# A change to a kernel

A Trainium2 kernel in Tile. Each change is traced through the code before it is run; then its result is given, and at the end why.

## The inputs

From the reference program:

~~~python
D_MODEL = 1024
BATCH = 1
SEQ = 256
DEPTH = 2
N_HEADS = 8
KV_HEADS = 2
GROUP = N_HEADS // KV_HEADS
HEAD_DIM = 64
Q_DIM = N_HEADS * HEAD_DIM
KV_DIM = KV_HEADS * HEAD_DIM
WINDOW = 128
BLOCK = 128
NUM_BUCKETS = 32
MAX_DISTANCE = 128
CONV_DIM = 512
CONV_WIDTH = 31
N_BRANCHES = 2
GATE_DIM = N_BRANCHES * D_MODEL
IN_DIM = Q_DIM + 2 * KV_DIM + 2 * CONV_DIM + GATE_DIM
D_FF = 2816
PLE_DIM = 256
NEG_INF = -1e9
kernel_name = "hybrid_gated_swa_conformer_encoder"
_drawn_inputs = setup_inputs
def setup_inputs(seed: int = 0) -> dict:
    key = jax.random.key(seed)
    ks = jax.random.split(key, 26)
    f32 = jnp.float32
    def w(k, shape, fan_in):
        return jax.random.normal(k, shape, f32) * (fan_in ** -0.5)
    def gain(k, shape):
        return 1.0 + 0.02 * jax.random.normal(k, shape, f32)
    L, D = DEPTH, D_MODEL
    return {
        "x": jax.random.normal(ks[0], (BATCH, SEQ, D), f32),
        "p": jax.random.normal(ks[1], (DEPTH, BATCH, SEQ, PLE_DIM), f32),
        "rel_bias": 0.1 * jax.random.normal(ks[2], (NUM_BUCKETS, N_HEADS), f32),
        "norm_ffn1": gain(ks[3], (L, D)),
        "w_ffn1_in": w(ks[4], (L, D, 2 * D_FF), D),
        "w_ffn1_out": w(ks[5], (L, D_FF, D), D_FF),
        "norm_mix": gain(ks[6], (L, D)),
        "w_in": w(ks[7], (L, D, IN_DIM), D),
        "q_norm": gain(ks[8], (L, HEAD_DIM)),
        "k_norm": gain(ks[9], (L, HEAD_DIM)),
        "sink": 0.5 * jax.random.normal(ks[10], (L, N_HEADS), f32),
        "conv_w": w(ks[11], (L, CONV_WIDTH, CONV_DIM), CONV_WIDTH),
        "conv_b": 0.02 * jax.random.normal(ks[12], (L, CONV_DIM), f32),
        "conv_ln_g": gain(ks[13], (L, CONV_DIM)),
        "conv_ln_b": 0.02 * jax.random.normal(ks[14], (L, CONV_DIM), f32),
        "w_attn_out": w(ks[15], (L, Q_DIM, D), Q_DIM),
        "w_conv_out": w(ks[16], (L, CONV_DIM, D), CONV_DIM),
        "w_o": w(ks[17], (L, D, D), D),
        "norm_ffn2": gain(ks[18], (L, D)),
        "w_ffn2_in": w(ks[19], (L, D, 2 * D_FF), D),
        "w_ffn2_out": w(ks[20], (L, D_FF, D), D_FF),
        "norm_pe": gain(ks[21], (L, D)),
        "w_pe_gate": w(ks[22], (L, D, D), D),
        "w_pe_proj": w(ks[23], (L, PLE_DIM, D), PLE_DIM),
    }
def setup_inputs(seed=0):
    import zlib
    import numpy as np
    out = dict(_drawn_inputs(seed))
    spreads = {}
    factors = {'rel_bias': 8.0,
     'norm_ffn1': 5.686,
     'norm_mix': 6.101,
     'q_norm': 8.0,
     'k_norm': 8.0,
     'sink': 8.0,
     'conv_b': 14.215,
     'conv_ln_g': 18.909,
     'conv_ln_b': 24.563,
     'norm_ffn2': 6.232,
     'norm_pe': 64.0}
    for name, (base, spread) in spreads.items():
        noise = np.random.default_rng([zlib.crc32(name.encode()), seed]).standard_normal(out[name].shape)
        drawn = base * np.exp(spread * noise) if base else spread * noise
        out[name] = __import__('jax').numpy.asarray(drawn.astype(out[name].dtype))
    for name, factor in factors.items():
        out[name] = (out[name] * factor).astype(out[name].dtype)
    return out
~~~

## The kernel

This version passes the check below. Parts that the changes do not touch are left out, as marked.

~~~python
import math
from contextlib import ExitStack
import concourse.bass as bass
import concourse.tile as tile
from concourse import mybir
from concourse.masks import make_identity
from concourse._compat import with_exitstack
F32 = mybir.dt.float32
F32R = mybir.dt.float32r
AF = mybir.ActivationFunctionType
ALU = mybir.AluOpType
AX = mybir.AxisListType
P = 128
T = 256
NT = T // P
D = 1024
KD = D // P
L = 2
FF = 2816
KF = FF // P
HD = 64
QD = 512
CD = 512
KC = CD // P
TAPS = 31
PAD = TAPS // 2
GROUP = 4
NH = 8
PLE = 256
NREL = 512
NEG = -1e9
N = 512
LOOK = 6
RAW_BUFS = 4
BACKGROUND = 800
WEIGHTS_LAG = 100
ATTN = 7
W_BUFS = 7
DOWN_TAIL = 3
class Weights:
    def __init__(self, tc, raw_pool, w_pool):
        self.tc, self.nc = tc, tc.nc
        self.raw_pool, self.w_pool = raw_pool, w_pool
        self.units, self.specs = [], []
        self.raw, self.ready, self.held, self.hooks = {}, {}, {}, []
        self.next_load = self.next_prep = self.next_get = 0
        self.rest, self.pin, self.lag = 0, None, 0
# ... lines 48 to 61 left out
    def prep_upto(self, i):
        nc = self.nc
        while self.next_prep <= min(i, len(self.specs) - 1):
# ... lines 65 to 68 left out
            lo = self.w_pool.tile([P, 2 * N], F32R, name="w_lo")
            hv = hi[:, : k * n].rearrange("p (k n) -> p k n", n=n)
            lv = lo[:, : k * n].rearrange("p (k n) -> p k n", n=n)
            for u, k0, s0, d0, w in pieces:
                src = self.raw[u][:, k0 : k0 + k, s0 : s0 + w]
                parts = (
# ... lines 75 to 88 left out
    def later(self, n, fn):
        self.hooks.append((self.next_get + n - 1, fn))
    def finish(self):
        for _, fn in self.hooks:
            fn()
        self.hooks = []
# ... lines 95 to 97 left out
        self.hooks = [h for h in self.hooks if h[0] > i]
        for fn in due:
# ... lines 100 to 107 left out
def encoder_kernel(ctx: ExitStack, tc: tile.TileContext, a: dict, out: bass.AP):
    nc = tc.nc
    PS = bass.MemoryType.PSUM
    const = ctx.enter_context(tc.tile_pool(name="const", bufs=1))
    raw_pool = ctx.enter_context(tc.tile_pool(name="raw_pool", bufs=RAW_BUFS))
    w_pool = ctx.enter_context(tc.tile_pool(name="w_pool", bufs=W_BUFS))
    xp = ctx.enter_context(tc.tile_pool(name="xp", bufs=1))
    tmp = ctx.enter_context(tc.tile_pool(name="tmp", bufs=2))
    dram = ctx.enter_context(tc.tile_pool(name="dram", bufs=1, space=bass.MemoryType.DRAM))
    accp = ctx.enter_context(tc.tile_pool(name="accp", bufs=3, space=PS))
    trp = ctx.enter_context(tc.tile_pool(name="trp", bufs=2, space=PS))
    def acc_tile(name):
        return accp.tile([P, NT, N], F32, name=name, tag="acc")
    def tr_tile(name):
        return trp.tile([P, N], F32, name=name, tag="tr")
    def tok(t):
        return slice(t * P, (t + 1) * P)
    def cols(c):
        return slice(c * N, (c + 1) * N)
    ident = const.tile([P, P], F32, name="ident")
# ... lines 128 to 143 stand in the diff
            if name in ("q_norm", "k_norm"):
                for hf in range(2):
                    load(tile_[r0 : r0 + L, hf * HD : (hf + 1) * HD], a[name])
                r0 += L
                continue
# ... lines 149 to 163 stand in the diff
    def rows_of(w, k0, k, c0, n):
        return w[k0 * P : (k0 + k) * P, c0 : c0 + n].rearrange("(k p) n -> p k n", p=P)
    def block(w, k0, k, c0):
        u = ws.unit(k, N, [(whole, rows_of(w, k0, k, c0, N))])
        for i in range(0, k, 2):
# ... lines 169 to 175 stand in the diff
            ])
            for i in range(0, k, 2):
                ws.spec(2, N, [(u, i, 0, 0, N)])
    def ffn_specs(w_in, w_out, quick=False):
        for j in range(KF // 2):
            twin(w_in, j * 256, FF + j * 256, quick and j == 0)
        for c in range(2):
            for k0 in range(0, KF, 4):
                block(w_out, k0, min(4, KF - k0), c * N)
    def mix_specs(l):
# ... lines 186 to 197 stand in the diff
                block(w, k0, 4, g0 + c * N)
        w = a["w_attn_out"][l]
        for c in range(2):
            src = w[:, cols(c)].rearrange("(v c p) n -> v p c n", v=2, p=HD)
            u = ws.unit(KC, N, [
                (lambda v: v[0:HD], src[0]),
                (lambda v: v[HD : 2 * HD], src[1]),
            ])
            for i in range(0, KC, 2):
                ws.spec(2, N, [(u, i, 0, 0, N)])
        for c in range(2):
            block(a["w_conv_out"][l], 0, KC, c * N)
        for c in range(2):
            for k0 in (0, 4):
# ... lines 212 to 227 stand in the diff
    nc.gpsimd.memset(eps5, 1e-5)
    def pcol(name, l, k):
        c0, n = col[name]
        return par[:, c0 + l * n + k : c0 + l * n + k + 1]
    def parts(pool, k, name, **kw):
        return (
            pool.tile([P, k, T], F32R, name=name + "h", **{n: (v + "h" if n == "tag" else v) for n, v in kw.items()}),
            pool.tile([P, k, T], F32R, name=name + "l", **{n: (v + "l" if n == "tag" else v) for n, v in kw.items()}),
        )
    def mm3(ps, x, kx, t, w, k, first, last):
        (xh, xl), (wh, wl) = x, w
        xh, xl = xh[:, kx, tok(t)], xl[:, kx, tok(t)]
        nc.tensor.matmul(ps, xh, wh[:, k, :], start=first, stop=False)
        nc.tensor.matmul(ps, xh, wl[:, k, :], start=False, stop=False)
        nc.tensor.matmul(ps, xl, wh[:, k, :], start=False, stop=last)
    pending = []
# ... lines 244 to 252 stand in the diff
                held.append((w, done, k))
            else:
                for i in range(k):
                    for t in range(NT):
                        mm3(acc[:, t, :n], x, done + i, t, w, i, done + i == 0, done + i == n_k - 1)
            if done == 0:
                flush()
            done += k
        for t in range(NT):
            for w, k0, k in held:
                for i in range(k):
                    mm3(acc[:, t, :n], x, k0 + i, t, w, i, k0 + i == 0, k0 + i == n_k - 1)
            if held and after:
                after(t)
    def split(dst, src):
# ... lines 268 to 299 stand in the diff
            nc.gpsimd.tensor_scalar(out=m, in0=m, scalar1=1e-6, scalar2=None, op0=ALU.add)
            self.r = tmp.tile([P, NT], F32, name="r_x")
            nc.scalar.activation(out=self.r, in_=m, func=AF.Sqrt)
            nc.vector.reciprocal(out=self.r, in_=self.r)
            newton(self.r, m, NT)
            self.eps = tmp.tile([P, NT], F32, name="eps_x")
# ... lines 306 to 330 stand in the diff
            load(cw_ld[:, l, :], a["conv_w"][l].rearrange("t (c p) -> (t c) p", p=P))
        onehot = hp.tile([33, NREL], F32, name="onehot")
        load(onehot, a["onehot"])
        rb = const.tile([33, NH], F32, name="rb")
        nc.gpsimd.memset(rb[32:33, :], NEG)
        load(rb[0:32, :], a["rel_bias"])
        sink = const.tile([P, L * NH], F32, name="sink")
        load(sink, a["sink"].rearrange("l h -> (l h)").partition_broadcast(P))
# ... lines 339 to 345 stand in the diff
        for l in range(L):
            ps = tr_tile("ps_cw")
            nc.tensor.transpose(ps[:, : TAPS * KC], cw_ld[:, l, :], ident[: TAPS * KC, : TAPS * KC])
            nc.scalar.copy(out=cw[:, l].rearrange("p t c -> p (t c)"), in_=ps[:, : TAPS * KC])
        late["cw"] = cw
        kg = const.tile([P, L], F32, name="kg")
        cq, ck = col["q_norm"][0], col["k_norm"][0]
        nc.vector.scalar_tensor_tensor(
            out=kg, in0=par[:, cq : cq + L], scalar=HD ** -0.5, in1=par[:, ck : ck + L], op0=ALU.mult, op1=ALU.mult
        )
        late["kg"] = kg
        ps = tr_tile("ps_rb")
# ... lines 358 to 371 stand in the diff
            def evac():
                hh = tmp.tile([P, NT, 256], F32, name="hh")
                for t in range(NT):
                    sg = tmp.tile([P, 256], F32, name="sg")
                    nc.scalar.activation(out=sg, in_=acc[:, t, :256], func=AF.Silu, scale=x.rt(t))
                    nc.vector.scalar_tensor_tensor(
                        out=hh[:, t, :], in0=acc[:, t, 256:], scalar=x.rt(t), in1=sg, op0=ALU.mult, op1=ALU.mult
                    )
                def turn_h():
                    ps = tr_tile("ps_h").rearrange("p (f t) -> p f t", f=2)
                    for f in range(2):
                        for t in range(NT):
# ... lines 384 to 390 stand in the diff
                hooks[j]()
            gate_up(j)
        nm = nxt()
        def add(t, c, acc):
            xs = x_tok[:, t, cols(c)]
            nc.vector.scalar_tensor_tensor(out=xs, in0=acc[:, t, :], scalar=0.5, in1=xs, op0=ALU.mult, op1=ALU.add)
        return update(nm, KF, h, add, DOWN_TAIL)
    def update(nm, n_k, x, add, tail):
        turns = []
# ... lines 400 to 413 left out
    def mix(l, st, nxt):
        u = st.x
        cw, kg, bias, sink = (late[n] for n in ("cw", "kg", "bias", "sink"))
        with tc.tile_pool(name="mix_pool", bufs=1) as mp:
            cpad = mp.tile([P, KC, T + 2 * PAD], F32, name="cpad", tag="cpad")
            nc.gpsimd.memset(cpad[:, :, 0:PAD], 0.0)
            nc.gpsimd.memset(cpad[:, :, PAD + T :], 0.0)
            y = mp.tile([P, KC, T], F32, name="y")
            background = tc.cur_priority + BACKGROUND
            ws.lag = WEIGHTS_LAG
# ... lines 424 to 430 stand in the diff
                else:
                    nc.vector.scalar_tensor_tensor(
                        out=y[:, i, :], in0=src, scalar=w, in1=y[:, i, :], op0=ALU.mult, op1=ALU.add
                    )
            def conv_in(i):
                acc = acc_tile("ps_c")
                def evac():
                    cc = tmp.tile([P, NT, 256], F32, name="hh")
                    for t in range(NT):
                        sg = tmp.tile([P, 256], F32, name="sg")
# ... lines 441 to 444 left out
                    def turn_c():
                        ps = tr_tile("ps_ct").rearrange("p (f t) -> p f t", f=2)
# ... lines 447 to 451 left out
                        for t in range(TAPS):
                            for f in range(2):
                                tc.cur_priority = background + KC * t + i + f
                                tap(i + f, t)
                        tc.cur_priority = p0
                    ws.later(1, turn_c)
# ... lines 458 to 463 stand in the diff
            def head_norms(ps, heads):
                n = 2 * heads
                ms = tmp.tile([P, n], F32, name="ms", tag=f"ms{n}", bufs=1)
                r = tmp.tile([P, n], F32, name="rh", tag=f"rh{n}", bufs=1)
                for t in range(2):
# ... lines 469 to 474 left out
                for t in range(2):
                    s = slice(t * heads, (t + 1) * heads)
                    nc.gpsimd.tensor_scalar(
                        out=ms[:, s], in0=ms[:, s], scalar1=st.eps[:, t : t + 1], scalar2=None, op0=ALU.add
                    )
                nc.scalar.activation(out=r, in_=ms, func=AF.Sqrt)
                nc.vector.reciprocal(out=r, in_=r)
                newton(r, ms, n)
                return r
            def keys_values():
                acc = acc_tile("ps_kv")
                def evac():
                    for t in range(2):
                        nc.scalar.activation(out=vt[:, t, :], in_=acc[:, t, P : 2 * P], func=AF.Copy, scale=st.rt(t))
                    rk = head_norms(acc, 2)
                    for t in range(2):
                        for h in range(2):
                            s = slice(h * HD, (h + 1) * HD)
                            nc.scalar.activation(
                                out=kn[:, t, s], in_=acc[:, t, s], func=AF.Copy,
                                scale=rk[:, 2 * t + h : 2 * t + h + 1],
                            )
                    ws.later(5, turn_k)
                def turn_k():
                    pt = tr_tile("ps_kt")
                    for t in range(2):
                        nc.tensor.transpose(pt[:, t * P : (t + 1) * P], kn[:, t, :], ident)
                    nc.scalar.activation(out=kT, in_=pt[:, :T], func=AF.Copy, scale=kg[:, l : l + 1])
                chunk(acc, KD, u, n=256)
                pending.append(evac)
            keys_values()
            qn = mp.tile([P, 2, GROUP, 2, HD], F32, name="qn", tag="sqq")
            qT = mp.tile([P, GROUP, T], F32, name="qT", tag="qT")
            def queries():
                acc = acc_tile("ps_q")
                def evac():
                    rq = head_norms(acc, NH)
                    for t in range(2):
                        for h in range(NH):
                            nc.scalar.activation(
                                out=qn[:, t, h % GROUP, h // GROUP, :], in_=acc[:, t, h * HD : (h + 1) * HD],
                                func=AF.Copy, scale=rq[:, t * NH + h : t * NH + h + 1],
                            )
                    ws.later(4, turn_q)
                def turn_q():
                    for c in range(0, GROUP, 2):
                        pt = tr_tile("ps_qt").rearrange("p (c t) -> p c t", c=2)
                        for i in range(2):
                            for t in range(2):
# ... lines 524 to 530 stand in the diff
            o = (
                mp.tile([P, GROUP, T], F32R, name="o_h"),
                mp.tile([P, GROUP, T], F32R, name="o_l"),
            )
            sc = {}
            o_ps = {}
            def scores(qb, v):
                ps = acc_tile("ps_s").rearrange("p b (c k) -> p (b c) k", c=2)
# ... lines 539 to 547 left out
                nm = tmp.tile([P, GROUP], F32, name="nm")
                for c in range(GROUP):
                    hd = l * NH + v * GROUP + c
                    nc.vector.tensor_tensor_reduce(
                        out=s[:, c, :], in0=ps[:, c, :], in1=bias[:, v * GROUP + c, off : off + T],
                        scale=1.0, scalar=sink[:, hd : hd + 1], op0=ALU.add, op1=ALU.max,
# ... lines 554 to 571 left out
            def attend(qb, v):
                s = sc.pop((qb, v))
                ps = acc_tile("ps_pt").rearrange("p b (c q) -> p b c q", c=GROUP)
                for b in range(2):
                    for c in range(GROUP):
                        nc.tensor.transpose(ps[:, b, c, :], s[:, c, b * P : (b + 1) * P], ident)
                pT = mp.tile([P, 2, GROUP * P], F32, name="pTs", tag="pTs", bufs=2)
                nc.scalar.copy(out=pT, in_=ps.rearrange("p b c q -> p b (c q)"))
                sc[qb, v] = pT
            def gather(qb, v):
                pT = sc.pop((qb, v))
                if v == 0:
                    o_ps[qb] = tr_tile("ps_o")
                for b in range(2):
                    nc.tensor.matmul(
                        o_ps[qb][v * HD : (v + 1) * HD, :],
                        vt[:, b, v * HD : (v + 1) * HD], pT[:, b, :],
                        start=b == 0, stop=b == 1,
# ... lines 590 to 596 stand in the diff
                (5, lambda: gather(0, 0)), (6, lambda: scores(1, 1)), (7, lambda: gather(0, 1)),
                (8, lambda: attend(1, 0)), (10, lambda: attend(1, 1)), (10, lambda: gather(1, 0)),
# ... lines 599 to 605 stand in the diff
                def evac():
                    for t in range(NT):
                        nc.scalar.activation(out=g[:, t, cols(c)], in_=acc[:, t, :], func=AF.Copy, scale=st.rt(t))
                chunk(acc, KD, u)
                pending.append(evac)
# ... lines 611 to 616 left out
            def attn_out(c):
                acc = acc_tile("ps_ao")
                def evac():
                    for t in range(NT):
                        gs = g[:, t, cols(c)]
# ... lines 622 to 665 stand in the diff
                [mp.tile([P, KC, T], F32R, name=f"ym_l{i}", tag="pTs", bufs=2) for i in range(2)],
            )
            class Halves:
                def __init__(self, tiles):
                    self.tiles = tiles
                def __getitem__(self, key):
                    p, k, t = key
                    return self.tiles[k // KC][p, k % KC, t]
            turns = []
            def merge(t, c, acc):
                gs = g[:, t, cols(2 + c)]
# ... lines 677 to 683 stand in the diff
            for c in range(2):
                acc = acc_tile("ps_co")
                chunk(acc, KC, yp, 2 if c else 0, after=lambda t: urgent(t, 1, acc))
                if c == 0:
                    pending.append(lambda acc=acc: [merge(t, 0, acc) for t in range(NT)])
# ... lines 689 to 691 left out
            def add(t, c, acc):
                xs = x_tok[:, t, cols(c)]
                nc.vector.tensor_tensor(out=xs, in0=acc[:, t, :], in1=xs, op=ALU.add)
            ws.lag = 0
            return update(nxt(), KD, (Halves(ym[0]), Halves(ym[1])), add, 2)
    def embed(l, st, nxt):
        pl = late.pop("pT")
# ... lines 699 to 730 stand in the diff
            return None
        turns.pop(0)()
        ws.later(2, turns.pop(0))
        nm.finish()
        return nm
    def embed_load(l):
        p_ld = tmp.tile([P, 2, PLE], F32, name="p_ld", tag="hh")
        tc.keep_in_program_order(nc.sync.dma_start(p_ld, a["p"][l, 0].rearrange("(t p) e -> p t e", p=P)))
        late["p_ld"] = p_ld
    def embed_input(hp):
        p_ld = late.pop("p_ld")
        pT = parts(hp, 2, "pT")
        ps = tr_tile("ps_pl").rearrange("p (e t) -> p e t", t=T)
        for e in range(2):
            for t in range(2):
                nc.tensor.transpose(ps[:, e, tok(t)], p_ld[:, t, e * P : (e + 1) * P], ident)
        split(pT, ps)
# ... lines 748 to 767 stand in the diff
    rel = np.arange(NREL) - 255
    n = np.abs(rel)
    nf = np.maximum(n, 1).astype(np.float32)
    large = 8 + (np.log(nf / np.float32(8)) / np.float32(math.log(16)) * np.float32(8)).astype(np.int32)
    bucket = np.where(rel > 0, 16, 0) + np.where(n < 8, n, np.minimum(large, 15))
# ... lines 773 to 795 left out
~~~

## The check

Each version is built for the chip and then run in the instruction-level simulator with its race detector on. The run must end, and the outputs must be finite and agree with the reference within bounds. A version can fail by a data race, a semaphore race, a deadlock, NaN or inf, wrong values, a read of memory that it has not written, or a refusal by the build. The simulator fills memory that was never written with NaN and refuses most reads of bytes that still belong to an earlier tile. Tile gives a tile its slot at its first write; tiles of one tag take their slots in the order in which the code first writes them, while other ready work may be reordered; a deadlock over slots is found when the kernel is built.

## Change 1, to the kernel above

~~~diff
--- before.py
+++ after.py
@@ -128,16 +128,11 @@
     make_identity(nc, ident)
     x_tok = xp.tile([P, NT, D], F32, name="x_tok")
     xv = a["x"][0].rearrange("(t p) d -> p t d", p=P)
-    gains = {}
-    def load_gain(key, row, queue):
-        g = xp.tile([P, D], F32, name="gain", tag="gain")
-        tc.keep_in_program_order(queue.dma_start(g, row.partition_broadcast(P)))
-        gains[key] = g
-    nc.sync.dma_start(x_tok[:, 0, :], xv[:, 0, :])
-    load_gain(("norm_ffn1", 0), a["norm_ffn1"][0], nc.scalar)
-    nc.sync.dma_start(x_tok[:, 1, :], xv[:, 1, :])
+    for i in range(4):
+        q = slice(i * 256, (i + 1) * 256)
+        nc.scalar.dma_start(x_tok[:, :, q], xv[:, :, q])
     col = {}
-    par = const.tile([P, 32], F32, name="par")
+    par = const.tile([P, 96], F32, name="par")
     def load_params(tile_, rows, load):
         r0 = 0
         for name in rows:
@@ -149,15 +144,18 @@
             n = a[name].shape[1] // P
             load(tile_[r0 : r0 + L * n, :], a[name].rearrange("l (k p) -> (l k) p", p=P))
             r0 += L * n
-    def place_params(tile_, rows):
+    def place_params(tile_, rows, c0):
         r0 = 0
         for name in rows:
             n = 1 if name in ("q_norm", "k_norm") else a[name].shape[1] // P
-            col[name] = (r0, n)
+            col[name] = (c0 + r0, n)
             r0 += L * n
         ps = tr_tile("ps_par")
         nc.tensor.transpose(ps[:, :r0], tile_[:r0, :], ident[:r0, :r0])
-        nc.scalar.copy(out=par[:, :r0], in_=ps[:, :r0])
+        nc.scalar.copy(out=par[:, c0 : c0 + r0], in_=ps[:, :r0])
+        return c0 + r0
+    rows_first = const.tile([L * KD, P], F32, name="rows_first")
+    load_params(rows_first, ("norm_ffn1",), nc.sync.dma_start)
     ws = Weights(tc, raw_pool, w_pool)
     def whole(v):
         return v
@@ -169,7 +167,7 @@
             ws.spec(2, N, [(u, i, 0, 0, N)])
     def twin(w, c0, c1, quick=False):
         h = N // 2
-        for k0, k in ((0, 2), (2, 2), (4, 4)) if quick else ((0, 4), (4, 4)):
+        for k0, k in ((0, 2), (2, 2), (4, 2), (6, 2)) if quick else ((0, 4), (4, 4)):
             u = ws.unit(k, N, [
                 (lambda v: v[:, :, :h], rows_of(w, k0, k, c0, h)),
                 (lambda v: v[:, :, h:], rows_of(w, k0, k, c1, h)),
@@ -186,12 +184,12 @@
         w = a["w_in"][l]
         c0 = QD + 2 * P
         twin(w, c0, c0 + CD)
+        twin(w, c0 + 256, c0 + CD + 256)
         ukv = ws.unit(KD, 256, [(whole, rows_of(w, 0, KD, QD, 256))])
         for i in range(2):
             ws.spec(KC, 256, [(ukv, i * KC, 0, 0, 256)])
         for k0 in (0, 4):
             block(w, k0, 4, 0)
-        twin(w, c0 + 256, c0 + CD + 256)
         g0 = QD + 2 * P + 2 * CD
         for c in range(4):
             for k0 in (0, 4):
@@ -212,16 +210,14 @@
                 block(a["w_o"][l], k0, 4, c * N)
     def pe_specs(l):
         for c in range(2):
-            block(a["w_pe_proj"][l], 0, 2, c * N)
             for k0 in (0, 4):
                 block(a["w_pe_gate"][l], k0, 4, c * N)
+            block(a["w_pe_proj"][l], 0, 2, c * N)
     for l in range(L):
         ffn_specs(a["w_ffn1_in"][l], a["w_ffn1_out"][l], quick=l == 0)
         mix_specs(l)
         ffn_specs(a["w_ffn2_in"][l], a["w_ffn2_out"][l])
         pe_specs(l)
-    ones_c = const.tile([P, P], F32, name="ones_c")
-    nc.gpsimd.memset(ones_c, 1.0 / CD)
     eps6 = const.tile([P, 1], F32, name="eps6")
     nc.gpsimd.memset(eps6, 1e-6)
     eps5 = const.tile([P, 1], F32, name="eps5")
@@ -244,9 +240,11 @@
     def flush():
         while pending:
             pending.pop(0)()
-    def chunk(acc, n_k, x, tail=0, n=N, after=None):
+    def chunk(acc, n_k, x, tail=0, n=N, after=None, before=None):
         done, held = 0, []
         while done < n_k:
+            if before:
+                before(done)
             w = ws.get()
             k = w[0].shape[1]
             if n_k - done <= 2 * tail:
@@ -268,32 +266,49 @@
         hi, lo = dst
         nc.scalar.copy(out=hi, in_=src)
         nc.vector.tensor_tensor(out=lo, in0=src, in1=hi.bitcast(F32), op=ALU.subtract)
-    def turn(x, k0, t, src):
-        ps = tr_tile("ps_x").rearrange("p (f q) -> p f q", q=P)
-        for f in range(4):
-            nc.tensor.transpose(ps[:, f, :], src[:, f * P : (f + 1) * P], ident)
-        split([h[:, k0 : k0 + 4, tok(t)] for h in x], ps)
+    def turn(x, k0, ts, src, gain=None):
+        n = 4 // len(ts)
+        ps = tr_tile("ps_x")
+        v = ps.rearrange("p (f q) -> p f q", f=n)
+        for f in range(n):
+            for i, t in enumerate(ts):
+                nc.tensor.transpose(
+                    v[:, f, i * P : (i + 1) * P], src[:, t, (k0 + f) * P : (k0 + f + 1) * P], ident
+                )
+        if gain is not None:
+            name, l = gain
+            c = col[name][0] + l * KD + k0
+            xg = tmp.tile([P, N], F32, name="xg", tag="row", bufs=3)
+            xv_ = xg.rearrange("p (f q) -> p f q", f=n)
+            g_ = par[:, c : c + n].unsqueeze(2).broadcast_to([P, n, N // n])
+            nc.vector.tensor_tensor(out=xv_, in0=v, in1=g_, op=ALU.mult)
+            v = xv_
+        q = slice(ts[0] * P, (ts[-1] + 1) * P)
+        split([h[:, k0 : k0 + n, q] for h in x], v)
     def newton(r, v, n):
         t = tmp.tile([P, n], F32, name="nwt", tag=f"nwt{n}")
         nc.gpsimd.tensor_tensor(out=t, in0=r, in1=r, op=ALU.mult)
         nc.gpsimd.tensor_tensor(out=t, in0=t, in1=v, op=ALU.mult)
         nc.gpsimd.tensor_scalar(out=t, in0=t, scalar1=-0.5, scalar2=1.5, op0=ALU.mult, op1=ALU.add)
         nc.gpsimd.tensor_tensor(out=r, in0=r, in1=t, op=ALU.mult)
+    def with_urgency(fn):
+        with tc.high_priority(offset=300):
+            fn()
     def table(func):
         tc.keep_in_program_order(nc.scalar.preload_act_table(func))
     class Norm:
         def __init__(self, x, gain):
-            self.x, self.gain = x, gains.pop(gain)
+            self.x, self.gain = x, gain
             self.ss = tmp.tile([P, NT, 2], F32, name="ss")
-        def scale(self, t, c):
-            xg = tmp.tile([P, N], F32, name="xg", tag="row", bufs=3)
-            nc.vector.tensor_tensor(out=xg, in0=x_tok[:, t, cols(c)], in1=self.gain[:, cols(c)], op=ALU.mult)
+        def square(self, t, c):
             junk = tmp.tile([P, N], F32, name="sqj", tag="row", bufs=3)
             nc.scalar.activation(
                 out=junk, in_=x_tok[:, t, cols(c)], func=AF.Square, scale=D ** -0.5,
                 accum_out=self.ss[:, t, c : c + 1],
             )
-            return lambda: turn(self.x, c * KC, t, xg)
+        def scale(self, t, c):
+            self.square(t, c)
+            return lambda: turn(self.x, c * KC, [t], x_tok, self.gain)
         def finish(self):
             m = tmp.tile([P, NT], F32, name="ms_x")
             nc.gpsimd.tensor_tensor(out=m, in0=self.ss[:, :, 0], in1=self.ss[:, :, 1], op=ALU.add)
@@ -306,25 +321,23 @@
             nc.gpsimd.tensor_scalar(out=self.eps, in0=m, scalar1=1e-6, scalar2=None, op0=ALU.mult)
         def rt(self, t):
             return self.r[:, t : t + 1]
-    def residual(nm, evac):
-        def after(c, acc):
-            def fn(t):
-                with tc.high_priority(offset=200):
-                    evac(t, c, acc)
-                    return nm.scale(t, c)
-            return fn
-        return after
     cur = Norm(parts(xp, KD, "x0", tag="xa"), ("norm_ffn1", 0))
-    for t in range(NT):
-        for c in range(2):
-            cur.scale(t, c)()
-    cur.finish()
+    n_par = place_params(rows_first, ("norm_ffn1",), 0)
+    def first(done):
+        turn(cur.x, done, [0, 1], x_tok, cur.gain)
+        ws.rest = max(0, LOOK - 1 - done // 2)
+        if done == KD - 2:
+            for t in range(NT):
+                for c in range(2):
+                    cur.square(t, c)
+            cur.finish()
+            ws.rest = 0
     late = {}
-    rows_late = ("conv_b", "conv_ln_g", "conv_ln_b", "q_norm", "k_norm")
+    rows_late = ("norm_mix", "norm_ffn2", "norm_pe", "conv_b", "conv_ln_g", "conv_ln_b", "q_norm", "k_norm")
     def late_loads(hp):
         def load(dst, src):
             tc.keep_in_program_order(nc.sync.dma_start(dst, src))
-        rows = hp.tile([32, P], F32, name="rows_late")
+        rows = hp.tile([80, P], F32, name="rows_late")
         load_params(rows, rows_late, load)
         cw_ld = hp.tile([TAPS * KC, L, P], F32, name="cw_ld")
         for l in range(L):
@@ -339,7 +352,7 @@
         late["sink"] = sink
         late["ld"] = rows, cw_ld, onehot, rb
     def late_params():
-        place_params(late["ld"][0], rows_late)
+        place_params(late["ld"][0], rows_late, n_par)
     def late_tables(hp):
         rows, cw_ld, onehot, rb = late.pop("ld")
         cw = const.tile([P, L, TAPS, KC], F32, name="cw")
@@ -358,14 +371,18 @@
         nc.tensor.matmul(ps[:NH, :NREL], rb, onehot, start=True, stop=True)
         tb = hp.tile([NH, NREL], F32, name="tb")
         nc.vector.tensor_copy(tb, ps[:NH, :NREL])
-        tb_d = dram.tile([P, NH, NREL], F32, name="tb_d")
-        nc.gpsimd.dma_start(tb_d.rearrange("q h m -> h q m"), tb.unsqueeze(1).broadcast_to([NH, P, NREL]))
+        late["tb"] = tb
+    def late_write():
+        tb_d = dram.tile([NH, NREL], F32, name="tb_d")
+        tc.keep_in_program_order(nc.sync.dma_start(tb_d, late.pop("tb")))
+        late["tb_d"] = tb_d
+    def late_bias():
         bias = const.tile([P, NH, 3 * P], F32, name="bias")
-        base = tb_d[:, :, :]
-        skew = bass.AP(base.tensor, base.offset + P - 1, [[NH * NREL - 1, P], [NREL, NH], [1, 3 * P]])
-        nc.gpsimd.dma_start(bias, skew)
+        base = late.pop("tb_d")[:, :]
+        skew = bass.AP(base.tensor, base.offset, [[1, P], [NREL, NH], [1, 3 * P]])
+        tc.keep_in_program_order(nc.sync.dma_start(bias, skew))
         late["bias"] = bias
-    def ffn(hp, l, x, nxt, hooks):
+    def ffn(hp, l, x, nxt, hooks, start=None):
         h = parts(hp, KF, "h")
         def gate_up(j):
             acc = acc_tile("ps_gu")
@@ -384,7 +401,7 @@
                             nc.tensor.transpose(ps[:, f, tok(t)], hh[:, t, f * P : (f + 1) * P], ident)
                     split([p[:, 2 * j : 2 * j + 2, :] for p in h], ps)
                 ws.later(2, turn_h)
-            chunk(acc, KD, x.x)
+            chunk(acc, KD, x.x, before=start if j == 0 else None)
             pending.append(evac)
         for j in range(KF // 2):
             if j in hooks:
@@ -424,7 +441,16 @@
             def tap(i, t):
                 src = cpad[:, i, t : t + T]
                 w = cw[:, l, t, i : i + 1]
-                if t == 0:
+                if i == 0:
+                    if t == 0:
+                        nc.gpsimd.tensor_scalar(
+                            out=y[:, i, :], in0=src, scalar1=w, scalar2=pcol("conv_b", l, i), op0=ALU.mult, op1=ALU.add
+                        )
+                        return
+                    part = tmp.tile([P, T], F32, name="part")
+                    nc.gpsimd.tensor_scalar(out=part, in0=src, scalar1=w, scalar2=None, op0=ALU.mult)
+                    nc.gpsimd.tensor_tensor(out=y[:, i, :], in0=part, in1=y[:, i, :], op=ALU.add)
+                elif t == 0:
                     nc.vector.tensor_scalar(
                         out=y[:, i, :], in0=src, scalar1=w, scalar2=pcol("conv_b", l, i), op0=ALU.mult, op1=ALU.add
                     )
@@ -458,6 +484,7 @@
                 chunk(acc, KD, u)
                 pending.append(evac)
             conv_in(0)
+            conv_in(2)
             vt = mp.tile([P, 2, P], F32, name="vt")
             kn = mp.tile([P, 2, P], F32, name="kn")
             kT = mp.tile([P, T], F32, name="kT")
@@ -524,7 +551,10 @@
                                 nc.tensor.transpose(
                                     pt[:, i, t * P : (t + 1) * P], qn[:, t, c + i].rearrange("p v d -> p (v d)"), ident
                                 )
-                        nc.scalar.copy(out=qT[:, c : c + 2, :], in_=pt)
+                        nc.scalar.copy(
+                            out=qT[:, c : c + 2, :].rearrange("p c (t q) -> p (c t) q", q=P),
+                            in_=pt.rearrange("p c (t q) -> p (c t) q", q=P)[:, :, ::-1],
+                        )
                 chunk(acc, KD, u)
                 pending.append(evac)
             queries()
@@ -590,7 +620,7 @@
                     )
                 if v == 1:
                     ov = o_ps.pop(qb).rearrange("p (c q) -> p c q", c=GROUP)
-                    split([p[:, :, tok(qb)] for p in o], ov)
+                    split([p[:, :, tok(qb)] for p in o], ov[:, :, ::-1])
             for at, fn in (
                 (0, lambda: scores(0, 0)), (1, lambda: scores(0, 1)),
                 (3, lambda: attend(0, 0)), (4, lambda: scores(1, 0)), (5, lambda: attend(0, 1)),
@@ -599,7 +629,6 @@
                 (12, lambda: gather(1, 1)),
             ):
                 ws.later(at + ATTN, fn)
-            conv_in(2)
             g = mp.tile([P, NT, 4 * N], F32, name="g")
             def gates(c):
                 acc = acc_tile("ps_g")
@@ -622,44 +651,44 @@
                         nc.vector.tensor_tensor(out=gs, in0=acc[:, t, :], in1=gs, op=ALU.mult)
                 chunk(acc, KC, o)
                 pending.append(evac)
-            ysq = mp.tile([P, KC, T], F32, name="ysq", tag="sqq")
             yp = (
                 mp.tile([P, KC, T], F32R, name="y_h", tag="sqq"),
                 mp.tile([P, KC, T], F32R, name="y_l", tag="qT"),
             )
-            def two(r):
-                return r.unsqueeze(1).broadcast_to([P, 2, T])
-            def ln_mean():
-                ps = tr_tile("ps_mu")
-                for i in range(KC):
-                    nc.tensor.matmul(ps[:, :T], ones_c, y[:, i, :], start=i == 0, stop=i == KC - 1)
+            yn = mp.tile([P, NT, N], F32, name="yn", tag="pTs", bufs=2)
+            def ln_by_token():
+                for t in range(NT):
+                    ps = tr_tile("ps_yt")
+                    for i in range(KC):
+                        nc.tensor.transpose(ps[:, i * P : (i + 1) * P], y[:, i, tok(t)], ident)
+                    six = tmp.tile([P, 6], F32, name="six")
+                    nc.vector.bn_stats(out=six, in_=ps)
+                    mv = tmp.tile([P, 2], F32, name="mv")
+                    nc.vector.bn_aggr(out=mv, in_=six)
+                    rs = tmp.tile([P, 1], F32, name="rs")
+                    nc.scalar.activation(out=rs, in_=mv[:, 1:2], func=AF.Sqrt, bias=eps5)
+                    nc.vector.reciprocal(out=rs, in_=rs)
+                    nc.vector.tensor_scalar(
+                        out=yn[:, t, :], in0=ps, scalar1=mv[:, 0:1], scalar2=rs, op0=ALU.subtract, op1=ALU.mult
+                    )
+                table(AF.Silu)
+            def ln_by_channel():
                 for i in range(0, KC, 2):
-                    nc.vector.tensor_tensor(
-                        out=y[:, i : i + 2, :], in0=y[:, i : i + 2, :], in1=two(ps[:, :T]), op=ALU.subtract
-                    )
-                    nc.scalar.activation(out=ysq[:, i : i + 2, :], in_=y[:, i : i + 2, :], func=AF.Square)
-            def ln_scale():
-                ps = tr_tile("ps_var")
-                for i in range(KC):
-                    nc.tensor.matmul(ps[:, :T], ones_c, ysq[:, i, :], start=i == 0, stop=i == KC - 1)
-                sd = tmp.tile([P, T], F32, name="sd", tag="sg")
-                nc.scalar.activation(out=sd, in_=ps[:, :T], func=AF.Sqrt, bias=eps5)
-                rs = tmp.tile([P, T], F32, name="rs", tag="sg")
-                nc.vector.reciprocal(out=rs, in_=sd)
-                table(AF.Silu)
-                for i in range(0, KC, 2):
-                    nc.vector.tensor_tensor(out=y[:, i : i + 2, :], in0=y[:, i : i + 2, :], in1=two(rs), op=ALU.mult)
-                    for j in range(i, i + 2):
+                    ps = tr_tile("ps_yc").rearrange("p (f t) -> p f t", f=2)
+                    for f in range(2):
+                        for t in range(NT):
+                            nc.tensor.transpose(ps[:, f, tok(t)], yn[:, t, (i + f) * P : (i + f + 1) * P], ident)
+                    for f in range(2):
                         nc.scalar.activation(
-                            out=y[:, j, :], in_=y[:, j, :], func=AF.Silu,
-                            scale=pcol("conv_ln_g", l, j), bias=pcol("conv_ln_b", l, j),
+                            out=y[:, i + f, :], in_=ps[:, f, :], func=AF.Silu,
+                            scale=pcol("conv_ln_g", l, i + f), bias=pcol("conv_ln_b", l, i + f),
                         )
                     split([p[:, i : i + 2, :] for p in yp], y[:, i : i + 2, :])
             attn_out(0)
             squash(0)
             squash(2)
-            ln_mean()
-            ws.later(2, ln_scale)
+            with_urgency(ln_by_token)
+            ws.later(2, lambda: with_urgency(ln_by_channel))
             attn_out(1)
             ym = (
                 [mp.tile([P, KC, T], F32R, name=f"ym_h{i}", tag="s", bufs=2) for i in range(2)],
@@ -677,7 +706,7 @@
                 gm = g[:, t, cols(c)]
                 nc.vector.tensor_tensor(out=gs, in0=acc[:, t, :], in1=gs, op=ALU.mult)
                 nc.vector.tensor_tensor(out=gm, in0=gm, in1=gs, op=ALU.add)
-                turns.append(lambda: turn((ym[0][c], ym[1][c]), 0, t, gm))
+                turns.append(lambda: turn((ym[0][c], ym[1][c]), 0, [t], g[:, :, cols(c)]))
             def urgent(t, c, acc):
                 with tc.high_priority(offset=300):
                     merge(t, c, acc)
@@ -699,32 +728,37 @@
         last = l == L - 1
         nm = None if last else nxt()
         turns = []
-        def finish(t, c, pp, acc, h=slice(0, N)):
+        sg = {}
+        def sigmoid(c, acc):
+            for t in range(NT):
+                sg[t, c] = tmp.tile([P, N], F32, name="sge", tag="hh")
+                nc.scalar.activation(out=sg[t, c], in_=acc[:, t, :], func=AF.Sigmoid, scale=st.rt(t))
+        def finish(t, c, pp, h=slice(0, N)):
             xs = x_tok[:, t, c * N + h.start : c * N + h.stop]
-            n = h.stop - h.start
-            sg = tmp.tile([P, N], F32, name="sge", tag="row", bufs=3)
-            nc.scalar.activation(out=sg[:, :n], in_=acc[:, t, h], func=AF.Sigmoid, scale=st.rt(t))
-            nc.vector.tensor_tensor(out=sg[:, :n], in0=pp[:, t, h], in1=sg[:, :n], op=ALU.mult)
-            nc.vector.tensor_tensor(out=xs, in0=sg[:, :n], in1=xs, op=ALU.add)
+            s_ = sg[t, c][:, h]
+            nc.vector.tensor_tensor(out=s_, in0=pp[:, t, h], in1=s_, op=ALU.mult)
+            nc.vector.tensor_tensor(out=xs, in0=s_, in1=xs, op=ALU.add)
             if last:
                 lo = c * N + h.start
-                nc.sync.dma_start(out[0, tok(t), lo : lo + n], xs)
+                nc.sync.dma_start(out[0, tok(t), lo : lo + h.stop - h.start], xs)
             else:
                 turns.append(nm.scale(t, c))
-        def urgent(t, pp, acc):
+        def urgent(t, pp):
             with tc.high_priority(offset=300):
                 if last and t == NT - 1:
                     for i in range(2):
-                        finish(t, 1, pp, acc, slice(i * N // 2, (i + 1) * N // 2))
+                        finish(t, 1, pp, slice(i * N // 2, (i + 1) * N // 2))
                 else:
-                    finish(t, 1, pp, acc)
+                    finish(t, 1, pp)
         for c in range(2):
+            acc = acc_tile("ps_pe")
+            chunk(acc, KD, st.x)
+            with tc.high_priority(offset=200):
+                sigmoid(c, acc)
             pp = acc_tile("ps_pp")
-            chunk(pp, 2, pl)
-            acc = acc_tile("ps_pe")
-            chunk(acc, KD, st.x, 4 if c else 0, after=lambda t: urgent(t, pp, acc))
+            chunk(pp, 2, pl, 1 if c else 0, after=lambda t: urgent(t, pp))
             if c == 0:
-                pending.append(lambda pp=pp, acc=acc: [finish(t, 0, pp, acc) for t in range(NT)])
+                pending.append(lambda pp=pp: [finish(t, 0, pp) for t in range(NT)])
                 if not last:
                     ws.later(3, lambda: [turns.pop(0)() for _ in range(2)])
         if last:
@@ -748,20 +782,18 @@
         late["pT"] = pT
     for l in range(L):
         with tc.tile_pool(name="ffn1_pool", bufs=1) as hp:
-            hooks = {1: lambda: late_loads(hp), 3: late_params, 4: lambda: late_tables(hp)} if l == 0 else {}
-            hooks[2] = lambda: load_gain(("norm_mix", l), a["norm_mix"][l], nc.gpsimd)
-            cur = ffn(hp, l, cur, lambda: Norm(parts(xp, KD, f"xm{l}", tag="xa"), ("norm_mix", l)), hooks)
-        load_gain(("norm_ffn2", l), a["norm_ffn2"][l], nc.gpsimd)
+            hooks = {
+                1: lambda: late_loads(hp), 3: late_params, 4: lambda: late_tables(hp), 5: late_write, 7: late_bias
+            } if l == 0 else {}
+            cur = ffn(
+                hp, l, cur, lambda: Norm(parts(xp, KD, f"xm{l}", tag="xa"), ("norm_mix", l)), hooks,
+                first if l == 0 else None,
+            )
         cur = mix(l, cur, lambda: Norm(parts(xp, KD, f"xf{l}", tag="xa"), ("norm_ffn2", l)))
         with tc.tile_pool(name="ffn2_pool", bufs=1) as hp:
             xe = parts(hp, KD, "xe")
-            hooks = {
-                0: lambda: embed_load(l), 2: lambda: embed_input(hp),
-                3: lambda: load_gain(("norm_pe", l), a["norm_pe"][l], nc.gpsimd),
-            }
+            hooks = {0: lambda: embed_load(l), 2: lambda: embed_input(hp)}
             cur = ffn(hp, l, cur, lambda: Norm(xe, ("norm_pe", l)), hooks)
-            if l + 1 < L:
-                load_gain(("norm_ffn1", l + 1), a["norm_ffn1"][l + 1], nc.gpsimd)
             cur = embed(l, cur, lambda: Norm(parts(xp, KD, f"xn{l}", tag="xa"), ("norm_ffn1", l + 1)))
 def rel_onehot():
     import numpy as np
~~~

### Trace

1. The hunks in order.
 - x is loaded in four column quarters on the scalar queue. The gain tiles go, and `par` grows to 96 columns.
 - `place_params` takes a base `c0`, and `rows_first` [16, P] is new.
 - Quick `twin` becomes four units of 2. The second conv twin spec moves before kv, and pe specs put gate before proj. `ones_c` goes.
 - `chunk` gains `before`, and `turn` transposes x_tok and applies the gain from `par`. `residual` goes and `first` comes.
 - The late rows hold the norms, and the bias table goes through a [NH, NREL] DRAM tile at hooks 5 and 7.
 - Conv channel block 0 taps move to GpSimd, and `conv_in(2)` moves forward.
 - qT is written reversed and `ov` is read reversed.
 - LayerNorm is done by token with `bn_stats`, with `yn` in tag pTs.
 - Embed computes the sigmoid first, in tag hh.

2. Parameter columns. norm_ffn1 takes 2*8 = 16, so `n_par` = 16. The late rows are 16+16+16 for the norms, 8+8+8 for conv, and 2+2, which is 76 ≤ 80 rows. 16+76 = 92 ≤ 96 columns. `col` includes the base, and both `pcol` and `kg` read through it. norm_mix is placed by hook 3, ahead of the Norm that ends ffn1. Every transposed row has a load. No gap here.

3. `turn`. For `ts=[t]`, n = 4, v is [P, 4, 128], the gain is [P, 4, 128] and the destination is k0..k0+3 at tok(t). For `[0,1]`, n = 2, v is [P, 2, 256] and the destination is all 256 tokens. The gain index is `col + l*8 + k0`. VectorE has one PSUM input (v) and one SBUF input, which is legal. Does a delayed turn read a changed x_tok? The next writer is the next block's `add`, emitted after the turns. Merge passes `g[:, :, cols(c)]` with k0 = 0, the same bytes as gm.

4. `first`. The quick specs are 2 wide, so done runs 0, 2, 4, 6. Each trip writes x0 for done and done+1 before the matmuls on them. At 6 the four squares fill `ss`, then `finish` makes `r`. The evac that reads `x.rt(t)` is only flushed in gate_up(1). `ws.rest` is 5, 4, 3, 2 and then 0; its consumer is left out.

5. Does something still use `residual`? Its `fn` returns the turn, but `chunk` discards the result of `after(t)`, and `update` has its own `turns`. It looks like dead code, though update's body is left out. `ones_c` was read only in the removed LN, and all `load_gain` calls printed are gone.

6. Bias skew. The old row p held tb[h, 127-p+j]. The new row p holds tb[h, p+j], which is the bias of query 127-p. The largest index is 127+7*512+383 = 4094 < 4096. `qT` reverses each 128-block: pt as (c t) q has 4 blocks, and qT likewise. So score row p is query 127-p, and the two agree. Softmax and sink are per row or head. The transposes keep the column order, and `ov[:, :, ::-1]` restores it for o. Both reversed operands are reads with step -1, and VectorE's other operands keep matching shapes. The DRAM write and the read are ordered by the tile tracking on `tb_d`, and hook 5 precedes hook 7. `tb` lives in hp, still open at 5.

7. GpSimd taps for i = 0 read cpad, cw and par in SBUF. t = 0 initialises y, and t = 1..30 add `part`. No PSUM operand appears. `part` rotates two 1 KiB slots, while the gain tile frees 4 KiB, so space does not grow.

8. LN. `ps` holds 4*128 = 512 channels of one token block, one bank. Six statistics are aggregated to mean and variance, eps5 is added under Sqrt, then reciprocal. `yn[:, t, :]` is written for t = 0, 1, then eight transposes back and Silu with the channel gain and bias. Tag pTs sees four attention tiles, yn, ym_l0, ym_l1. ym_l1 takes yn's slot after ln_by_channel, which is emitted inside attn_out(1), before merge. That order resolves. Tags sqq and qT: qn then y_h, qT then y_l, each old tile's last reader earlier in code.

9. Embed. Each c makes two sge tiles in hh (2 slots). The c = 0 pair is read by `finish`, flushed after the first get of c = 1, before c = 1's sigmoid is emitted. No circle. acc holds pp(0) and pe(1), within three. For pp at c = 1, tail 1: 2 ≤ 2, so it is held and `after` runs for each t. Spec order gate (4), proj (1) matches the chunks. `ws.later(3)` fires in c = 1's third get, with two turns present.

10. Moving `conv_in(2)`. Spec order conv0, conv2, kv, q, gates matches the calls. Let B be the get index after `queries()`. The query evac is flushed at get B, so turn_q fires at B+4, before scores(0,0) at B+6. Before the change B..B+3 were conv_in(2) and B+4..B+19 the gates. Now the gates are B..B+15 and attn_out(0) takes B+16 and B+17. With `ATTN = 7`, gather(0,1) fires at 7+7-1, B+13. But gather(1,0) is due at B+16 and gather(1,1) at B+18. If only the counters fired them, attn_out(0) would read `o` at tok(1) before its split was emitted, an unwritten read.

11. Is there a closing line? `Weights.finish` runs every outstanding hook and clears the list, and no printed line calls it. The end of the kernel loop and embed's last branch do not. So a call sits in left-out lines or nowhere, and lines 611 to 616, between gates and attn_out, are left out. A drain of the attention hooks there fits a helper that exists beside a tunable `ATTN`. With it, attend(1,1), gather(1,0) and gather(1,1) run in list order. The acc count is gates(3) pending plus one attend, within three; tr holds o_ps plus none other. The printed lines do not settle this.

12. Conv tr tiles and hooks. The turn_c hooks fire one get after their flush, in queries or kv gets, and write cpad blocks 2, 3 before their taps. The taps at background priority feed ln_by_token, which waits on y. GpSimd work needs no tr slot, so no cycle.

13. Weighing. Every change traced is consistent in arithmetic. The riskiest access is attn_out(0)'s read of `o` for token block 1, two gets ahead of gather(1,1). It is closed only if the unprinted lines call `ws.finish()`; otherwise the first fault is a read of memory never written. The existence of that method, with no other printed caller, tips the forecast to a pass, with the unwritten read as the main alternative.

Verdict before the run: it passes the check (chance of passing: 62 in 100).

### Result

The version read memory that it had not written, or went out of bounds.

~~~text
RuntimeError: Attempt to read data for sbuf tensor o_h_2139 (id: 356) accessed memory that's potentially conflicting with
  - hh_104 (line 230, id: 15)
~~~

## Trying a fix

Step 10 found it: `o_h_2139` is the high tile of `o`, read by `attn_out(0)` at B+16 before `gather(1, 1)` at B+18; `hh_104` (line 230) is ffn1's old high `h` tile. The outstanding attention hooks must run before that call, keeping `conv_in(2)` early.

~~~diff
--- before.py
+++ after.py
@@ -685,4 +685,5 @@
                         )
                     split([p[:, i : i + 2, :] for p in yp], y[:, i : i + 2, :])
+            ws.finish()
             attn_out(0)
             squash(0)
~~~

After the gates, `finish` emits `attend(1, 1)`, `gather(1, 0)` and `gather(1, 1)` in list order, so both halves of `o` are written before the chunk reads them. One gates accumulator is pending and one is needed by `attend`, within three; tag pTs holds two tiles, both read before `yn`. Other pending hooks would also run early, though none is printed. A second fault hidden in the new LayerNorm or embed code remains the main risk. Chance of passing: 82 in 100.

The patched version passed the check.

The run confirms that emitting the outstanding attention hooks before `attn_out(0)` closes the unwritten read; the patched version was not run on a chip. It cures the fault: the split into `tok(1)` of `o` now comes before its reader in code. It gives up the counted spacing of the last three attention steps, which now come back to back after the gates. A smaller offset for `gather(1, 1)` would be another place to mend.

## Why change 1 failed

The rule is that a reader waits only for writes that the code has emitted before it. `later` counts gets from its registration, so a hook's place depends on how many gets follow. In the passing kernel `conv_in(2)` supplied four of them after the registration, and `attn_out(0)` began at B+20. By the code a chip would be harmed too, since half the tokens would use stale data (not run).

The trace in hindsight. Step 10 had the counts right. Step 11 then argued them away with an unseen `ws.finish()` between gates and `attn_out`, because the helper exists beside a tunable `ATTN`, and step 13 rested the pass on that guess. The patched version adds that very call.

The printed numbers spoke against the guess. Before the change, `conv_in(2)` plus the gates took B to B+19, so the hook at B+18 ran by its counter alone. The passing kernel needed no drain there, and the change removed exactly the four gets that gave this margin. A helper's existence is no evidence of a call at one place.

Step 8's statement on tag pTs and step 10's timing of `turn_q` and `scores(0,0)` hold on recount. Step 12 misplaces one hook without consequence: the `turn_c` of `conv_in(0)` fires in the second get of `conv_in(2)`, and only that of `conv_in(2)` fires in a kv get.

To carry over. When a chunk of work is moved across the point where countdown hooks are registered, recount each hook's firing index against the first reader of its result. Do not close a mismatch with an assumed drain when the old counts already worked without one.
